# A change to a kernel

A Trainium2 kernel in raw Bass. Each change is traced through the code before it is run; then its result is given, and at the end why.

## The inputs

From the reference program:

~~~python
D_MODEL = 1024
BATCH = 1
SEQ = 512
DEPTH = 2
CTX_LEN = 256
GRID_W = 64
BLOCK = 128
WINDOW = 128
ROPE_BASE = 10000.0
EPS = 1e-6
NEG_INF = -1e30
H_A = 8
HKV_A = 2
G_A = H_A // HKV_A
HD_A = 64
SCALE_A = HD_A ** -0.5
H_B = 8
Q_LORA = 384
KV_LORA = 256
NOPE_B = 64
ROPE_B = 32
V_B = 64
SCALE_B = (NOPE_B + ROPE_B) ** -0.5
W_C = 512
CONV_K = 3
W_BRANCH = 512
IN_SIZES = (H_A * HD_A, HKV_A * HD_A, HKV_A * HD_A, W_BRANCH,
            Q_LORA, KV_LORA, ROPE_B, W_BRANCH,
            W_C, W_C, W_C, W_BRANCH,
            D_MODEL, D_MODEL, D_MODEL)
D_IN = sum(IN_SIZES)
HEAD_DIM = 64
Q_BLOCK = 128
NEG_BIG = -1e30
F_MIN = 1e-6
A_HEADS = 6
A_KV_HEADS = 2
ROPE_THETA = 10000.0
B_HEADS = 4
B_KEY_DIM = 64
B_CHUNK = 64
C_HEADS = 6
C_KV_HEADS = 2
C_BRANCHES = ((128, 1), (512, 4), (2048, 16))
D_FF = 2816
CONV_W = 3
A_W = A_HEADS * HEAD_DIM
B_W = B_HEADS * HEAD_DIM
B_K = B_HEADS * B_KEY_DIM
C_W = C_HEADS * HEAD_DIM
MIX_W = A_W + B_W + C_W
IN_W = sum(SPLITS)
def setup_inputs(seed=0):
    out = dict(first_inputs(seed))
    for name, value in second_inputs(seed + 1).items():
        if name != "x":
            out[name + "_2"] = value
    return out
def setup_inputs(seed=0):
    import zlib
    import numpy as np
    out = dict(_drawn_inputs(seed))
    spreads = {}
    factors = {'sink': 8.0,
     'g_qa': 8.0,
     'g_kva': 8.0,
     'b_ada_2': 2.681,
     'norm_g_2': 4.975,
     'a_q_norm_2': 8.0,
     'a_k_norm_2': 8.0,
     'b_out_norm_2': 8.0,
     'c_q_norm_2': 8.0,
     'c_k_norm_2': 8.0,
     'conv_b_2': 7.842}
    for name, (base, spread) in spreads.items():
        noise = np.random.default_rng([zlib.crc32(name.encode()), seed]).standard_normal(out[name].shape)
        drawn = base * np.exp(spread * noise) if base else spread * noise
        out[name] = jnp.asarray(drawn.astype(out[name].dtype))
    for name, factor in factors.items():
        out[name] = (out[name] * factor).astype(out[name].dtype)
    return out
~~~

## The kernel

This version passes the check below. Parts that the changes do not touch are left out, as marked.

~~~python
import numpy as np
import concourse.bass as bass
from concourse import mybir
from contextlib import ExitStack
F32 = mybir.dt.float32
F32R = mybir.dt.float32r
I32 = mybir.dt.int32
ALU = mybir.AluOpType
ACT = mybir.ActivationFunctionType
AX = mybir.AxisListType
P = 128
DM = 1024
KD = DM // P
SEQ = 512
CTX = 256
NT = SEQ + CTX
NXB = SEQ // P
NTB = NT // P
# ... lines 19 to 21 left out
NEG = -1e30
# ... lines 23 to 25 left out
HEADS_A, HEADS_B = 8, 8
SCALE_B = float(96) ** -0.5
# ... lines 28 to 34 left out
LEVELS = (4, 8, 16, 32, 64)
# ... lines 36 to 38 left out
    rows = []
# ... lines 40 to 63 left out
    for name, key, source, start, n in rows:
# ... lines 65 to 71 left out
VECTOR_BATCHES, COLUMN = vector_rows()
# ... lines 73 to 78 left out
def constants():
    ident = np.eye(P, dtype=np.float32)
    ones = np.ones((P, P), np.float32)
    blocks = np.kron(np.eye(2, dtype=np.float32), np.ones((64, 64), np.float32))
    def rotation(n, group):
        half = group // 2
# ... lines 85 to 90 left out
    rows = SEQ // 64
# ... lines 92 to 101 left out
    after = np.where(k <= q, 0.0, NEG).astype(np.float32)
# ... lines 103 to 109 left out
    count = np.zeros(d.shape, np.float64)
# ... lines 111 to 113 left out
    bias = [np.where(count > 0, -float(s) * np.abs(d) + np.log(np.maximum(count, 1)), NEG) for s in slopes]
    bias = np.concatenate(bias, 1)
# ... lines 116 to 131 left out
ATTENTION_ROWS = rows_of(*[("mod2", 0, c) for c in range(ATTENTION_CHUNKS)])
FEED_ROWS = rows_of(("mod2", 0, MOD2_CHUNKS - 1), *[("mod2", 1, c) for c in range(MOD2_CHUNKS)])
class Ledger:
    def __init__(self, known):
        self.known, self.events, self.count = known, {}, {}
    def up(self, sem, key=None):
        n = self.count[sem.name] = self.count.get(sem.name, 0) + 1
        if key is not None:
            assert (sem.name, key) not in self.events, (sem.name, key)
            self.events[sem.name, key] = n
        return sem, 1
    def at(self, sem, key):
        if sem.name.startswith("evacuated"):
            return self.events["use", key]
        return self.known[sem.name, key] if self.known else 1
    def slot(self, key):
        return self.events["slot", key]
def program(nc, D, out, known, stop=None):
    led = Ledger(known)
    up, at = led.up, led.at
    ctx = ExitStack()
    with ctx:
        BASE = 16544
        ctx.enter_context(nc.sbuf_tensor("arena", [P, int(ARENA_KB * 256)], F32))
        def place(name, shape, kb, dt=F32):
            return nc.alloc_sbuf_tensor_at(name, shape, dt, offset=BASE + int(kb * 1024))
# ... lines 158 to 164 left out
        MA = R0 + 48
        MACC = place("MACC", [P, KD, NT], MA)
        MH = place("MH", [P, KD, NT], MA, F32R)
        WK = MA + 24
        RAWK = WK + 60
        NRAW, NWS = 3, 2
# ... lines 171 to 173 left out
        GV = [place(f"GV{i}", [P, NT], RAWK + 28 + 3 * i) for i in range(2)]
        CK = RAWK + 34
        VEC = place("VEC", [P, VCOLS], CK)
        CK += VCOLS * 4 / 1024
        CONST = place("CONST", [P, 7 * P], CK)
        CK += 7 * P * 4 / 1024
        ROPE = place("ROPE", [P, 4 * SEQ], CK)
        CK += 8
        ident, ones, blockones, rot_a, rot_32, mask_prev, mask_next = (CONST[:, i * P:(i + 1) * P] for i in range(7))
        cos_a, sin_a, cos_b, sin_b = (ROPE[:, i * SEQ:(i + 1) * SEQ] for i in range(4))
# ... lines 184 to 195 left out
        NMAX = place("NMAX", [P, 48], CK); CK += .1875
        RSUM = place("RSUM", [P, 48], CK); CK += .1875
# ... lines 198 to 207 left out
        YHE = place("YHE", [P, 4, NT], MA + 60, F32R)
        YLE = place("YLE", [P, 4, NT], MA + 72, F32R)
        SZE = [place(f"SZE{i}", [P, NT], MA + 24 + 3 * i) for i in range(2)]
        SGE = [place(f"SGE{i}", [P, NT], MA + kb) for i, kb in enumerate((30, 45))]
        TME = [place(f"TME{i}", [P, NT], MA + 33 + 3 * i) for i in range(2)]
# ... lines 213 to 216 left out
        QNH = place("QNH", [P, 3, NT], MA, F32R)
        QNL = place("QNL", [P, 3, NT], MA + 9, F32R)
        KVNH = place("KVNH", [P, 2, NT], MA + 18, F32R)
        KVNL = place("KVNL", [P, 2, NT], MA + 24, F32R)
        KR = place("KR", [P, NT], MA + 30)
        QA = place("QA", [P, 4, NT], MA + 33)
        KA = place("KA", [P, NT], MA + 45)
        VA = place("VA", [P, NTB, P], MA + 48)
        QLRAW = place("QLRAW", [P, 5, NT], MA + 51)
        SQM = [place(f"SQM{i}", [P, NT], MA + 66 + 3 * i) for i in range(3)]
        RSTDK = place("RSTDK", [P, NT], MA + 72)
        VCH = place("VCH", [P, NT], MA + 75)
        T1a = place("T1a", [P, SEQ], MA + 78)
        YUA = place("YUA", [P, 4, NT], MA + 33)
        SA = [place(f"SA{h}", [P, 640], MA + 51 + 2.5 * h) for h in range(2)]
# ... lines 232 to 245 stand in the diff
        MSUM = [place(f"MSUM{i}", [P, CHUNK], MA + 48 + 4 * i) for i in range(2)]
        VROWS = place("VROWS", [P, len(VECTOR_BATCHES) * P], MA + 77)
        WMOD = place("WMOD", [P, FIRST_CHUNKS * KD, CHUNK], MA)
        MROWS = place("MROWS", [P, 2 * FIRST_CHUNKS, 512], R0 + 24)
        CWIDE = place("CWIDE", [P, KD, 32], R0 + 32)
        PICK = place("PICK", [P, 2], R0 + 33)
        HH2 = place("HH2", [P, KD, SEQ], R0, F32R)
# ... lines 253 to 295 left out
        psum = [ctx.enter_context(nc.psum_tensor(f"ps{g}", [P, 1024], F32)) for g in range(4)]
        def sem(name):
            return ctx.enter_context(nc.semaphore(name))
        product_ready = sem("product_ready")
# ... lines 300 to 302 left out
        w_low = sem("w_low")
# ... lines 304 to 311 left out
        x_in = [sem(f"x_in{tb}") for tb in range(NTB)]
# ... lines 313 to 322 left out
        to_pe = sem("to_pe")
# ... lines 324 to 326 left out
        pool_out = sem("pool_out")
        units = []
        block = ctx.enter_context(nc.Block())
        def n_dmas(loads):
            return sum({"w_kvb_v": 2, "w_out_2": 5, "w_branch_a": 2}.get(x[0], 1) for x in loads)
# ... lines 332 to 334 left out
            return norm_low if "h" in key else split_low
        def at_split(key):
            return known["split", key] if known else 0
        PAIRS = [(j, qb) for j in range(HEADS_2 // 2) for qb in range(NXB)]
        def pair_probs(eng, a, l, n, h):
            key = (a, l, n, "s")
            if h == 1 and a == "a":
# ... lines 342 to 347 stand in the diff
        def segs(T):
            return [(0, SEQ)] if T == SEQ else [(0, SEQ), (SEQ, CTX)]
        def tokens(l):
            return NT if l == 0 else SEQ
        def merged(b):
            return (YH, YL, SZ, SG, TM) if b == 2 else (YHE, YLE, SZE, SGE, TME)
        def latent_units(l):
            got = []
            for j in range(HEADS_B // 2):
                for qb in range(NTB if l == 0 else NXB):
                    keys = [(0, SEQ)] if qb < NXB else []
                    got.append((j, qb, keys + [(SEQ, CTX)]))
            return got
        def window_units(l):
            got = []
            for j in range(HEADS_A // 2):
                for qb in range(NTB if l == 0 else NXB):
                    own, after = [(SEQ, CTX)], []
                    if qb < NXB:
                        first = max(qb - 1, 0)
                        own = [(first * P, (qb - first + 1) * P), (SEQ, CTX)]
                        after = [((qb + 1) * P, P)] if qb < NXB - 1 else []
                    tape = 0 if 0 < qb < NXB else P
                    got.append((j, qb, own + after, tape))
            return got
# ... lines 373 to 391 left out
        def attention_rows(l, n, window=False):
            half = len(ATTENTION_ROWS) // 2
# ... lines 394 to 402 left out
        def sum_tile(chunk, v):
# ... lines 404 to 406 left out
            slot = v if chunk[0] == "mod1" else chunk[2] % 2
# ... lines 408 to 446 left out
        def _(pe):
# ... lines 448 to 450 left out
            def open_group(key, g=None):
                if g is None:
                    if group[0] % 4 == held[0]:
                        group[0] += 1
                    g = group[0] % 4
                    group[0] += 1
                led.events["slot", key] = g
                if uses[g]:
                    pe.wait_ge(evacuated[g], uses[g])
                uses[g] += 1
                led.events["use", key] = uses[g]
                return psum[g]
            def take(key, loads):
                n = len(units)
                s = sum(1 for u in units if u[2])
                units.append((key, loads, True))
                led.events["unit", key] = n
                pe.wait_ge(w_low, s + 1)
                return WH[s % NWS], WL[s % NWS]
            def given_back(key):
                led.events["unit_used", key] = led.count[product_ready.name]
            def channels(ps, unit, kt, c0, width, H, L, T, k0=0, first=True, last=True, stride=P, new=None,
                         midway=None):
                wh, wl = unit
                for k in range(kt):
                    if midway is not None and k == kt // 2:
                        midway()
                    if new is not None:
                        pe.wait_ge(low_done(new(k0 + k)), at(low_done(new(k0 + k)), new(k0 + k)))
                    w = [x[:, k * stride + c0:k * stride + c0 + width] for x in (wh, wl)]
                    for i, (a, b) in enumerate(((w[0], H), (w[0], L), (w[1], H))):
                        for t0, tn in segs(T):
                            ins = nc.tensor.matmul(ps[0:width, t0:t0 + tn], a, b[:, k0 + k, t0:t0 + tn],
                                                   start=first and k == 0 and i == 0,
                                                   stop=last and k == kt - 1 and i == 2)
                return ins
            def token_major(ps, unit, kt, width, H, L, tb, off=0, stride=P):
                wh, wl = unit
# ... lines 489 to 669 left out
            def merge(l, b, T, first=None):
                for j in range(4):
# ... lines 672 to 674 left out
                    channels(ps, unit, KD, 0, P, HH, HL, T).then_inc(*up(product_ready, key))
# ... lines 676 to 695 left out
            def first_layer(l, first):
# ... lines 697 to 702 left out
                if l == 0:
                    pe.wait_ge(vec_in, 16 * sum(vector_dmas(b) for b in VECTOR_BATCHES[1:]))
# ... lines 705 to 716 left out
                nc.tensor.matmul(ps[:, 0:SEQ], rot_32, KR[:, 0:SEQ], start=True, stop=True).then_inc(
# ... lines 718 to 736 left out
                first = take((l, "zb", 0), z_load(l, 1, 0))
# ... lines 738 to 745 left out
                for m in range(KD):
                    unit = take((l, "wo", m), [("w_o", l * DM, KD, m * P, P, P)])
                    ps = open_group((l, "o", m))
                    channels(ps, unit, KD, 0, P, MH, ML, T, new=None if m else lambda k: (l, "m", k)).then_inc(*up(product_ready, (l, "o", m)))
                    given_back((l, "wo", m))
                first = take((l + 1, "qlb", 0), qlb_load(l + 1, 0)) if l + 1 < DEPTH else \
                    take(("2", 0) + FIRST_UNITS[0], first_load(0, 0))
                sum_accumulated((l, "post"), ACC, SQ, T, first)
                return first
            def latent_sum(l, name, n, T):
                ps = open_group((l, name))
                for i in range(n):
                    pe.wait_ge(act_out, at(act_out, ((l, name), "sq", i)))
                    for t0, tn in segs(T):
                        ins = nc.tensor.matmul(ps[:, t0:t0 + tn], ones, SQM[i][:, t0:t0 + tn], start=i == 0,
# ... lines 761 to 767 stand in the diff
                    ps = open_group((l, "qr_rot", t))
                    nc.tensor.matmul(ps[:, 0:SEQ], rot_32, QRP[:, t, 0:SEQ], start=True, stop=True).then_inc(
                        *up(product_ready, (l, "qr_rot", t)))
                for t in range(2):
                    unit = take((l, "wqr", t), qr_load(l, t)) if t else first
                    ps = open_group((l, "qr", t))
# ... lines 774 to 791 stand in the diff
                    token_major(ps, unit, 2, 512, KVNH, KVNL, tb, stride=512).then_inc(
                        *up(product_ready, (l, "vb", tb)))
                given_back((l, "wv"))
# ... lines 795 to 800 stand in the diff
                        got((l, "q", j))
# ... lines 802 to 828 stand in the diff
                    for h in range(2):
                        got(("B", l, n, "t", h))
                    if n == 0:
                        for tb in range(NTB):
                            got((l, "vb", tb))
                    o = [i for i, x in enumerate(parts) if x[0] == j and x[1] <= qb * P < x[1] + x[2]][0]
                    if o >= 2 and qb * P == parts[o][1]:
                        pe.wait_ge(act_out, at(act_out, ("B", l, "sums", o - 2)))
                    c = 512 * (o % 2) + qb * P - parts[o][1]
                    blocks = window_blocks(us[n])
                    for i, b in enumerate(blocks):
                        for h in range(2):
                            ins = nc.tensor.matmul(sums[64 * h:64 * h + 64, c:c + P],
                                                   VB[:, b, (2 * j + h) * 64:(2 * j + h + 1) * 64],
                                                   PT[n % 2][h][:, i * P:(i + 1) * P],
                                                   start=i == 0, stop=i == len(blocks) - 1)
                    ins.then_inc(*up(product_ready, ("B", l, n, "o")))
                pe.wait_ge(to_pe, at(to_pe, (l, "kr")))
                sums = open_group(("B", l, "sums"), 3)
# ... lines 848 to 857 left out
            def window_attention(l):
                us, parts = window_units(l), window_sums(l)
                N = len(us)
                def scores(n):
                    j, qb, keys, _ = us[n]
                    halves = [open_group(("A", l, n, "s", h), h) for h in range(2)]
                    c = 0
                    for i, (start, m) in enumerate(keys):
                        for h in range(2):
                            hs = slice(64 * h, 64 * h + 64)
# ... lines 868 to 878 left out
                def values(n):
                    j, qb, keys, _ = us[n]
# ... lines 881 to 889 left out
                    for i, b in enumerate(blocks):
                        for h in range(2):
                            hs = slice(64 * h, 64 * h + 64)
# ... lines 893 to 961 left out
            def beside(l):
                before = None
                for name, j in BESIDE:
                    wh, wl = w_in2(l, name, j)
# ... lines 966 to 1026 left out
            def pair_attention(l, a):
                def scores(n):
                    j, qb = PAIRS[n]
                    ps = open_group((a, l, n, "s"), n % 2)
                    for h in range(2):
                        hs = slice(64 * h, 64 * h + 64)
# ... lines 1033 to 1040 left out
                def values(n):
                    j, qb = PAIRS[n]
# ... lines 1043 to 1056 left out
                    for b in range(NXB):
                        for h in range(2):
                            hs = slice(64 * h, 64 * h + 64)
# ... lines 1060 to 1081 left out
            def recurrence(l, first):
# ... lines 1083 to 1087 left out
                for s, (t, d, i) in enumerate(ITEMS):
                    if not is_cross(s):
# ... lines 1090 to 1093 left out
                        for c in range(NXB):
                            for h in range(2):
                                hs = slice(64 * h, 64 * h + 64)
# ... lines 1097 to 1103 left out
                    halves = [open_group(("2", l, "cross", s, h)) for h in range(2)]
                    for n, (q, k, _, _) in enumerate(cross_blocks(d)):
                        for h in range(2):
                            hs = slice(64 * h, 64 * h + 64)
# ... lines 1108 to 1206 left out
        def _(sp):
# ... lines 1208 to 1226 left out
            for n, (key, loads, split) in enumerate(units):
# ... lines 1228 to 1232 left out
                for load in loads:
                    source, row0, kt, col, width, stride, off, base = (*load, 0, 0)[:8]
# ... lines 1235 to 1283 left out
        for n, (key, loads, split) in enumerate(units):
# ... lines 1285 to 1287 left out
            def ahead(key, by=1):
                upto = min(w_index(key) + by, len(split_units) - 1)
                while done[0] <= upto:
                    emit(done[0])
                    done[0] += 1
            return ahead
        @block.scalar
        def _(act):
            A = nc.scalar.activation
            def split_weights(s):
                n = split_units[s]
                act.wait_ge(loaded[n % NRAW], raw_count[n])
                if s >= NWS:
                    act.wait_ge(product_ready, led.events["unit_used", units[split_units[s - NWS]][0]])
                w = units[n]
                used = used_columns(w)
                A(WH[s % NWS][:, 0:used], RAW[n % NRAW][:, 0:used], ACT.Copy).then_inc(*up(w_high))
            ahead = make_ahead(act, split_weights)
            def ready(key):
                act.wait_ge(product_ready, at(product_ready, key))
                return psum[led.slot(key)]
            def freed(key):
                return up(evacuated[led.slot(key)], key)
            def value_is_there(n_key, source=None):
                if source:
                    act.wait_ge(evacuated[led.slot(source)], at(evacuated[led.slot(source)], source))
                else:
                    act.wait_ge(split_value, at(split_value, n_key))
            def high(n_key, H, T, source=None):
                n = at_split(n_key)
                value_is_there(n_key, source)
                A(H, GV[n % 2][:, 0:T], ACT.Copy).then_inc(*up(split_high, n_key))
# ... lines 1320 to 1336 left out
            def root_columns(key, T, n):
                ps = ready(key)
                A(RCOL[:, 0:T // P], ps[:, 0:T // P], ACT.Sqrt, bias=epsb[:, 0:1], scale=1.0 / n).then_inc(*freed(key))
            def keep_wide(key, wide, T):
                ps = ready((key, "wide"))
                A(wide[:, 0:T], ps[:, 0:T], ACT.Copy).then_inc(*freed((key, "wide")))
            def root(key, T, n, rstd):
                ps = ready(key)
                A(rstd[:, 0:T], ps[:, 0:T], ACT.Sqrt, bias=epsb[:, 0:1], scale=1.0 / n).then_inc(*freed(key))
            for tb in range(NTB):
                ps = ready(("xT", tb))
                A(XT[:, :, tb * P:(tb + 1) * P], ps[:, :].rearrange("p (k t) -> p k t", t=P), ACT.Copy).then_inc(
# ... lines 1349 to 1357 left out
            A(LB[:, 8:16], LB[:, 0:8], ACT.Exp).then_inc(*up(act_out, "lb_exp"))
            def latent_attention(l):
                us, parts = latent_units(l), window_sums(l)
                N = len(us)
                for n in range(N + 3):
                    if 1 <= n <= N:
                        key = ("B", l, n - 1, "t", 0)
                        keys = window_keys(us[n - 1])
                        ps = ready(key)
                        if n >= 3:
                            act.wait_ge(product_ready, at(product_ready, ("B", l, n - 3, "o")))
                        A(PT[(n - 1) % 2][0][:, 0:keys], ps[:, 0:keys], ACT.Copy).then_inc(*freed(key))
                    if n < N:
                        keys = window_keys(us[n])
                        for h in range(2):
                            key = ("B", l, n, "s", h)
                            act.wait_ge(to_act, at(to_act, ("B", l, n, h)))
# ... lines 1375 to 1381 stand in the diff
                            act.wait_ge(product_ready, at(product_ready, ("B", l, last, "o")))
                            A(YUB[:, j, t0:t0 + tn], psum[3][:, 512 * (o % 2):512 * (o % 2) + tn], ACT.Copy).then_inc(
                                *(freed(("B", l, "sums")) if o == len(parts) - 1 else up(act_out, ("B", l, "sums", o))))
            def window_attention(l):
                us, parts = window_units(l), window_sums(l)
                N = len(us)
                for n in range(N + 3):
                    if 1 <= n <= N:
                        key = ("A", l, n - 1, "t", 0)
                        keys = window_keys(us[n - 1])
# ... lines 1392 to 1394 left out
                        A(PTA[(n - 1) % 2][0][:, 0:keys], ps[:, 0:keys], ACT.Copy).then_inc(*freed(key))
                    if n < N:
                        keys = window_keys(us[n])
                        for h in range(2):
                            key = ("A", l, n, "s", h)
                            act.wait_ge(evacuated[led.slot(key)], at(evacuated[led.slot(key)], key))
# ... lines 1401 to 1403 left out
                            A(PA[n % 2][h][:, 0:keys], SA[h][:, 0:keys], ACT.Exp, bias=NMAX[:, c:c + 1], scale=-1.0,
                              accum_out=RSUM[:, c:c + 1]).then_inc(*up(probs_ready, ("A", l, n, h)))
                    for o, (j, t0, tn, last) in enumerate(parts):
                        if last == n - 3:
                            act.wait_ge(product_ready, at(product_ready, ("A", l, last, "o")))
                            A(YUA[:, j, t0:t0 + tn], psum[3][:, 512 * (o % 2):512 * (o % 2) + tn], ACT.Copy).then_inc(
                                *(freed(("A", l, "sums")) if o == len(parts) - 1 else up(act_out, ("A", l, "sums", o))))
                act.wait_ge(to_act, at(to_act, ("A", l, "sinks")))
                A(SMALL[:, 16:16 + 2 * N], SMALL[:, 16:16 + 2 * N], ACT.Exp).then_inc(*up(act_out, ("A", l, "sinks")))
# ... lines 1413 to 1426 left out
            def gates(l, b, T):
                for m0 in range(0, KD, 2):
                    ahead((l, "wb", b, m0))
                    for m in (m0, m0 + 1):
# ... lines 1431 to 1433 left out
                        if m >= 2:
                            old = (l, "br", b, m - 2)
                            act.wait_ge(evacuated[led.slot(old)], at(evacuated[led.slot(old)], old))
# ... lines 1437 to 1441 left out
            def first_layer(l):
# ... lines 1443 to 1455 left out
                for j in range(3):
# ... lines 1457 to 1460 left out
                    A(QLRAW[:, j, 0:T], ps[:, 0:T], ACT.Copy).then_inc(*freed(key))
                for j in range(2):
# ... lines 1463 to 1465 left out
                    A(QLRAW[:, 3 + j, :], ps[:, 0:NT], ACT.Copy).then_inc(*freed(key))
                    if j == 0:
                        root((l, "qlb"), T, 384, RSTD)
                    act.wait_ge(evacuated[led.slot(key)], at(evacuated[led.slot(key)], key))
# ... lines 1470 to 1475 left out
                A(KR[:, :], ps[:, 0:NT], ACT.Copy).then_inc(*freed(key))
# ... lines 1477 to 1480 left out
                A(VCH[:, :], ps[:, 0:NT], ACT.Copy).then_inc(*freed(key))
                for j in range(2):
                    high((l, "kvn", j), KVNH[:, j, :], NT)
                for j in range(5):
# ... lines 1485 to 1489 left out
                    A(dst, ps[:, 0:Tj], ACT.Copy, scale=0.125 if j < 4 else 1.0).then_inc(*freed(key))
                    if j == 0:
                        key = (l, "va")
                        ps = ready(key)
                        A(VA[:, :, :].rearrange("p b v -> p (b v)"), ps[:, 0:NT], ACT.Copy).then_inc(*freed(key))
                window_attention(l)
                for t in range(2):
                    key = (l, "qr", t)
                    ahead((l, "wqr", t))
# ... lines 1499 to 1512 stand in the diff
                    A(VB[:, tb, :], ps[:, 0:512], ACT.Copy).then_inc(*freed(key))
                latent_attention(l)
                merge(l, 1, T)
                merge(l, 0, T)
                for j in range(4):
                    key = (l, "cc", j)
                    ahead(key)
                    ps = ready(key)
                    if j:
                        act.wait_ge(evacuated[led.slot((l, "uc", j - 1))],
                                    at(evacuated[led.slot((l, "uc", j - 1))], (l, "uc", j - 1)))
                    A(CU[:, 0:T], ps[:, 0:T], ACT.Copy).then_inc(*freed(key))
# ... lines 1525 to 1529 left out
                for m in range(KD):
# ... lines 1531 to 1536 left out
                    for s, (t0, tn) in enumerate(segs(T)):
# ... lines 1538 to 1564 left out
            def beside_attention(l, a, n):
                if a == "a" and n == 0:
# ... lines 1567 to 1569 left out
                    A(HSUM[:, 56:64], ps[:, 0:8], ACT.Sqrt, bias=epsb[:, 0:1], scale=1.0 / 64).then_inc(*freed(key))
                    act.wait_ge(product_ready, at(product_ready, ("2", l, "b", 1, "sum")))
                    key = ("2", l, "b", "sum")
                    A(HSUM[:, 64:80], psum[led.slot(key)][:, 0:16], ACT.Sqrt, bias=epsb[:, 0:1],
                      scale=1.0 / 64).then_inc(*freed(key))
# ... lines 1575 to 1580 left out
            def pair_attention(l, a):
                N = len(PAIRS)
                for n in range(N + 3):
                    beside_attention(l, a, n)
                    if 1 <= n <= N:
# ... lines 1586 to 1589 left out
                        A(PT2[(n - 1) % 2][0][:, :], ps[:, 0:512], ACT.Copy).then_inc(*freed(key))
                    if n < N:
                        key = (a, l, n, "s")
                        for h in range(2):
                            if a == "c" and h == 1:
                                act.wait_ge(evacuated[led.slot(key)], at(evacuated[led.slot(key)], key))
# ... lines 1596 to 1601 left out
                            ins = A(P2[n % 2][h][:, :], src, ACT.Exp, bias=NMAX[:, c:c + 1],
                                    scale=-1.0 if a == "c" else 1.0, accum_out=RSUM[:, c:c + 1])
                            ins.then_inc(*(freed(key) if a == "a" and h else up(probs_ready, (a, l, n, h))))
                    if n >= 6 and (n - 6) % NXB == 0:
                        j = (n - 6) // NXB
                        act.wait_ge(product_ready, at(product_ready, (a, l, NXB * j + 3, "o")))
                        A(YU2[:, j, :], pair_sums(j), ACT.Copy).then_inc(*up(act_out, (a, l, "sums", j)))
# ... lines 1609 to 1623 left out
            def beside_kept(l, name, j):
# ... lines 1625 to 1633 left out
                else:
                    A(SS2[j % 2], halved(ps[:, 0:SEQ]), ACT.Square).then_inc(*up(act_out, ("2", l, a, j, "sq")))
                    A(QN2[a][:, j, :], ps[:, 0:SEQ], ACT.Copy,
                      scale=vec(f"{a}_q_norm_2" if j < 3 else f"{a}_k_norm_2", l)).then_inc(*freed(key))
# ... lines 1638 to 1654 left out
            def exponentials(l, s):
# ... lines 1656 to 1672 left out
                else:
                    half = LEVELS[i]
# ... lines 1675 to 1708 left out
            def second_layer(l):
# ... lines 1710 to 1727 left out
                for j in range(KF):
                    for s in range(2):
# ... lines 1730 to 1736 left out
                        A(U[:, :], ps[:, 0:SEQ], ACT.Identity, bias=vec("conv_b", l, c),
                          scale=vec("conv2", (l, 1), c)).then_inc(*up(act_out, ("2", l, "u", j, s)))
# ... lines 1739 to 1754 left out
            for tb in range(NXB):
                key = ("outT", tb)
                ps = ready(key)
                A(XOUT[:, tb, :], ps[:, 0:DM], ACT.Copy).then_inc(*up(act_out, key))
        @block.gpsimd
        def _(pool):
            def split_weights(s):
                n = split_units[s]
                pool.wait_ge(w_high, s + 1)
                if s >= NWS:
                    pool.wait_ge(product_ready, led.events["unit_used", units[split_units[s - NWS]][0]])
                used = used_columns(units[n])
                nc.gpsimd.tensor_tensor(WL[s % NWS][:, 0:used], RAW[n % NRAW][:, 0:used],
                                        WH[s % NWS][:, 0:used].bitcast(F32), ALU.subtract).then_inc(*up(w_low))
            ahead = make_ahead(pool, split_weights)
            def low(key, L, H, T):
                n = at_split(key)
                pool.wait_ge(split_high, at(split_high, key))
                nc.gpsimd.tensor_tensor(L, GV[n % 2][:, 0:T], H.bitcast(F32), ALU.subtract).then_inc(
# ... lines 1774 to 1783 left out
            def first_layer(l):
# ... lines 1785 to 1788 left out
                    ahead((l, "kvlb", j))
                for j in range(3):
                    low((l, "qn", j), QNL[:, j, 0:T], QNH[:, j, 0:T], T)
                ahead((l, "krb", 0))
                ahead((l, "vch", 0))
                for j in range(2):
                    low((l, "kvn", j), KVNL[:, j, :], KVNH[:, j, :], NT)
                for j in range(5):
# ... lines 1797 to 1804 stand in the diff
                        ahead((l, Z1[b], j), 2 if j < 3 else 1)
                        low((l, "y", b, j), YLE[:, j, 0:T], YHE[:, j, 0:T], T)
                    gates(l, b, T)
                for j in range(4):
                    for name in ("cc", "uc", "bc", "zc"):
                        ahead((l, name, j), 2 if name == "zc" else 1)
                    low((l, "y", 2, j), YL[:, j, 0:T], YH[:, j, 0:T], T)
# ... lines 1812 to 1818 left out
            def clear_diagonal(l, td):
# ... lines 1820 to 1823 left out
                nc.gpsimd.memset(DIAG[td % 2][:, :], 0.0).then_inc(*up(pool_out, ("2", l, "clear", td)))
# ... lines 1825 to 1860 left out
        def _(dve):
            V = nc.vector
            def ready(key):
                dve.wait_ge(product_ready, at(product_ready, key))
                return psum[led.slot(key)]
            def freed(key):
                return up(evacuated[led.slot(key)], key)
            def own(key):
                dve.wait_ge(evacuated[led.slot(key)], at(evacuated[led.slot(key)], key))
            def step(ins, key=None):
                s, _ = up(dve_step, key)
                ins.then_inc(s, 1)
                dve.wait_ge(s, led.count[s.name])
            def value(key):
# ... lines 1875 to 1878 left out
                if n >= 2:
                    done = low_done(split_n[n - 2])
                    dve.wait_ge(done, sum(1 for i in range(n - 1) if low_done(split_n[i]) is done))
# ... lines 1882 to 1884 left out
            def add_square(key, i, n, acc, sq, T):
# ... lines 1886 to 1891 left out
                else:
                    ins.then_inc(*up(to_pe, key))
                    dve.wait_ge(to_pe, led.count[to_pe.name])
# ... lines 1895 to 1900 left out
            def apply_norm(keys, x, scale, shift, rstd, H, L, T, rows=None):
# ... lines 1902 to 1910 left out
                for k in range(KD):
# ... lines 1912 to 1918 left out
                    else:
                        ins.then_inc(*valued(keys[k]))
                        dve.wait_ge(split_value, led.count[split_value.name])
# ... lines 1922 to 1929 left out
            V.tensor_reduce(PICK[:, :], ident.rearrange("p (g r) -> p r g", g=4)[:, 0:2, :], AX.X, ALU.add).then_inc(
# ... lines 1931 to 1961 left out
            def modulation_rows(rows):
                for chunk, k in rows:
# ... lines 1964 to 1974 left out
                    dve.wait_ge(dve_step, led.count[dve_step.name])
                    dve.wait_ge(mod_summed, led.count[mod_summed.name])
            def modulation_biases(rows):
                for chunk in completed(rows):
# ... lines 1979 to 1991 left out
                    dve.wait_ge(dve_step, led.count[dve_step.name])
            def first_modulation():
# ... lines 1994 to 2001 left out
                bias = VEC[:, COLUMN["b_mod", 0]:COLUMN["b_mod", 0] + n]
                step(V.tensor_tensor(MOD1[0][:, 0:n, 0], got[:, :, 0], bias, ALU.add))
                V.tensor_tensor(MOD1[0][:, 0:n, 1], got[:, :, 1], bias, ALU.add).then_inc(*freed(key))
                own(key)
            def rotate(key, x, cos, sin, temp, done):
                ps = ready(key)
                step(V.tensor_tensor(temp[:, :], ps[:, 0:SEQ], sin, ALU.mult))
                V.tensor_tensor(x, x, cos, ALU.mult).then_inc(*freed(key))
# ... lines 2010 to 2015 stand in the diff
                rotate((l, "qa_rot", j), x, cos_a, sin_a, T1a, (l, "qa", j))
            def pair_gate(l, b, j, T):
                key = (l, "yN", b, j)
                sz, yu = merged(b)[2][j % 2], (YUA, YUB)[b]
                ps = ready(key)
                own((l, Z1[b], j))
                if j == 0:
# ... lines 2023 to 2027 left out
                dve.wait_ge(split_value, led.count[split_value.name])
            def latent_attention(l):
                us = latent_units(l)
                N = len(us)
                for n in range(N + 1):
                    if n < N:
                        keys = window_keys(us[n])
                        for h in range(2):
                            ps = ready(("B", l, n, "s", h))
                            V.tensor_reduce(NMAX[:, 2 * n + h:2 * n + h + 1], ps[:, 0:keys], AX.X, ALU.max,
                                            negate=True).then_inc(*up(to_act, ("B", l, n, h)))
                    if n >= 1:
                        key = ("B", l, n - 1, "t", 1)
                        keys = window_keys(us[n - 1])
                        ps = ready(key)
                        if n >= 3:
                            dve.wait_ge(product_ready, at(product_ready, ("B", l, n - 3, "o")))
                        V.tensor_copy(PT[(n - 1) % 2][1][:, 0:keys], ps[:, 0:keys]).then_inc(*freed(key))
# ... lines 2046 to 2048 left out
                V.reciprocal(RINVB[:, 0:2 * N], RSUM[:, 0:2 * N]).then_inc(*up(to_pe, ("B", l, "inv")))
            def window_attention(l):
# ... lines 2051 to 2057 left out
                for n in range(N + 1):
                    if n < N:
                        j, qb, _, tape = us[n]
                        keys = window_keys(us[n])
                        for h in range(2):
# ... lines 2063 to 2067 left out
                            V.tensor_tensor_reduce(SA[h][:, 0:keys], ps[:, 0:keys], TAPE[:, tape:tape + keys], -1.0,
                                                   NSINK[:, low:low + 1], ALU.add, ALU.min,
                                                   NMAX[:, 2 * n + h:2 * n + h + 1]).then_inc(*freed(key))
                    if n >= 1:
                        key = ("A", l, n - 1, "t", 1)
                        keys = window_keys(us[n - 1])
# ... lines 2074 to 2076 left out
                        V.tensor_copy(PTA[(n - 1) % 2][1][:, 0:keys], ps[:, 0:keys]).then_inc(*freed(key))
# ... lines 2078 to 2118 left out
            def first_layer(l):
# ... lines 2120 to 2140 left out
                dve.wait_ge(split_value, led.count[split_value.name])
# ... lines 2142 to 2144 left out
                    gv = value((l, "kvn", j))
                    ins = V.scalar_tensor_tensor(gv[:, :], QLRAW[:, 3 + j, :], vec("g_kva", l, j), RSTDK[:, :],
                                                 ALU.mult, ALU.mult)
                    ins.then_inc(*valued((l, "kvn", j)))
                dve.wait_ge(split_value, led.count[split_value.name])
                own((l, "krb", 0))
                rotate((l, "kr_rot"), KR[:, 0:SEQ], cos_b, sin_b, T1a, (l, "kr"))
# ... lines 2152 to 2160 stand in the diff
                        pair_gate(l, b, j, T)
                        if l and b and j == 0:
                            modulation_biases(ATTENTION_ROWS[len(ATTENTION_ROWS) // 2:])
                    gates(l, b, T)
                for j in range(4):
                    ends = [0, SEQ + 1] + ([SEQ + 2, NT + 3] if T == NT else [])
                    for e in ends:
# ... lines 2168 to 2193 left out
                    dve.wait_ge(split_value, led.count[split_value.name])
# ... lines 2195 to 2225 left out
            def turn2(l, j):
# ... lines 2227 to 2235 left out
                dve.wait_ge(to_pe, led.count[to_pe.name])
# ... lines 2237 to 2264 left out
            def pair_attention(l, a):
                N = len(PAIRS)
                for n in range(N + 1):
                    if n < N:
                        j, qb = PAIRS[n]
# ... lines 2270 to 2494 left out
~~~

## The check

Each version is built for the chip and then run in the instruction-level simulator with its race detector on. The run must end, and the outputs must be finite and agree with the reference within bounds. A version can fail by a data race, a semaphore race, a deadlock, NaN or inf, wrong values, a read of memory that it has not written, or a refusal by the build. The simulator fills memory that was never written with NaN and refuses most reads of bytes that still belong to an earlier tile.

## Change 1, to the kernel above

~~~diff
--- before.py
+++ after.py
@@ -232,14 +232,14 @@
         PA = [[place(f"PA{i}{h}", [P, 640], MA + 56 + 5 * i + 2.5 * h) for h in range(2)] for i in range(2)]
         PTA = [[place(f"PTA{i}{h}", [P, 640], MA + 66 + 5 * i + 2.5 * h) for h in range(2)] for i in range(2)]
         TAPE = place("TAPE", [P, 640], MA + 76)
-        QNP = place("QNP", [P, 4, NT], MA + 48)
-        QRP = place("QRP", [P, 2, NT], MA + 60)
-        KNP = place("KNP", [P, 4, NT], MA + 66)
+        QS = place("QS", [P, HEADS_B, NT], MA + 48)
+        KS = [place(f"KS{h}", [P, NT], MA + kb) for h, kb in enumerate((0, 3, 6, 9, 12, 15, 45, 30))]
+        QRP = place("QRP", [P, 2, NT], MA + 72)
         T1 = place("T1", [P, SEQ], MA + 78)
-        VB = place("VB", [P, NTB, 512], MA)
+        VB = place("VB", [P, NTB, 512], MA + 72)
         YUB = place("YUB", [P, 4, NT], MA + 48)
-        PR = [[place(f"PR{i}{h}", [P, NT], MA + (78, 24)[i] + 3 * h) for h in range(2)] for i in range(2)]
-        PT = [[place(f"PT{i}{h}", [P, NT], MA + 12 + 6 * i + 3 * h) for h in range(2)] for i in range(2)]
+        PRS = [[place(f"PRS{i}{h}", [P, NT], RAWK + 12 + 4 * i + 8 * h) for h in range(2)] for i in range(NWS)]
+        PT = [[place(f"PT{i}{h}", [P, NT], MA + 18 + 6 * i + 3 * h) for h in range(2)] for i in range(2)]
         CU = place("CU", [P, NT], WK + 24)
         ZP = place("ZP", [P, NT + 4], WK + 27)
         CV = place("CV", [P, NT], WK + 31)
@@ -342,6 +342,18 @@
                 eng.wait_ge(evacuated[led.slot(key)], at(evacuated[led.slot(key)], key))
             else:
                 eng.wait_ge(probs_ready, at(probs_ready, (a, l, n, h)))
+        probs_slot = {}
+        def latent_probs(l, n, h):
+            return PRS[probs_slot[l]][h] if n % 2 else GV[h]
+        def nope_rows(head):
+            return slice(64 * (head % 2), 64 * (head % 2) + 64)
+        def rope_group(head):
+            return (2, 1, 3, 0)[head % 4]
+        def rope_rows(head):
+            return slice(32 * rope_group(head), 32 * rope_group(head) + 32)
+        def empty_rows(head):
+            g = rope_group(head) ^ 1
+            return slice(32 * g, 32 * g + 32)
         def vec(name, key, i=0):
             c = COLUMN[name, key] + i
             return VEC[:, c:c + 1]
@@ -761,7 +773,8 @@
                                                stop=i == n - 1)
                 ins.then_inc(*up(product_ready, (l, name)))
             def qr_load(l, t):
-                return [("w_qb", l * 384, 3, (4 * t + i) * 96 + 64, 32, P, 32 * i) for i in range(4)]
+                order = sorted(range(4 * t, 4 * t + 4), key=rope_group)
+                return [("w_qb", l * 384, 3, head * 96 + 64, 32, P, 32 * i) for i, head in enumerate(order)]
             def latent_projections(l, T, first):
                 def rotate_q(t):
                     got((l, "qr", t))
@@ -774,18 +787,21 @@
                     channels(ps, unit, 3, 0, P, QNH, QNL, T, new=None if t else lambda k: (l, "qn", k)).then_inc(
                         *up(product_ready, (l, "qr", t)))
                     given_back((l, "wqr", t))
+                for t in range(2):
+                    unit = take((l, "wq", t), [("w_qb", l * 384, 3, (4 * t + i) * 96, 64, 256, 64 * i) for i in range(4)])
+                    for j in (2 * t, 2 * t + 1):
+                        ps = open_group((l, "q", j))
+                        channels(ps, unit, 3, P * (j % 2), P, QNH, QNL, T, stride=256).then_inc(
+                            *up(product_ready, (l, "q", j)))
+                        if j % 2 == 0:
+                            rotate_q(t)
+                    given_back((l, "wq", t))
+                unit = take((l, "wk"), [("w_kvb", l * 256, 2, head * P, 64, 512, 64 * head) for head in range(HEADS_B)])
                 for j in range(4):
-                    unit = take((l, "wqk", j), [("w_qb", l * 384, 3, (2 * j + i) * 96, 64, P, 64 * i) for i in range(2)] +
-                                [("w_kvb", l * 256, 2, (2 * j + i) * P, 64, P, 64 * i, 384) for i in range(2)])
-                    ps = open_group((l, "q", j))
-                    channels(ps, unit, 3, 0, P, QNH, QNL, T).then_inc(*up(product_ready, (l, "q", j)))
-                    if j < 2:
-                        rotate_q(j)
                     ps = open_group((l, "k", j))
-                    wh, wl = unit
-                    channels(ps, (wh[:, 384:], wl[:, 384:]), 2, 0, P, KVNH, KVNL, NT,
+                    channels(ps, unit, 2, P * j, P, KVNH, KVNL, NT, stride=512,
                              new=None if j else lambda k: (l, "kvn", k)).then_inc(*up(product_ready, (l, "k", j)))
-                    given_back((l, "wqk", j))
+                given_back((l, "wk"))
                 unit = take((l, "wv"), [("w_kvb_v", l * 256, 2, 0, 512, 512)])
                 for tb in range(NTB):
                     ps = open_group((l, "vb", tb))
@@ -795,6 +811,7 @@
             def latent_attention(l):
                 us, parts = latent_units(l), window_sums(l)
                 N = len(us)
+                probs_slot[l] = sum(1 for u in units if u[2]) % NWS
                 def scores(n):
                     j, qb, keys = us[n]
                     if n and us[n - 1][0] != j or n == 0:
@@ -802,27 +819,23 @@
                         got((l, "k", j))
                         if j % 2 == 0:
                             pe.wait_ge(to_pe, at(to_pe, (l, "qr", j // 2)))
-                    halves = [open_group(("B", l, n, "s", h), h) for h in range(2)]
-                    qs, c = slice(qb * P, (qb + 1) * P), 0
-                    for i, (start, m) in enumerate(keys):
-                        for h in range(2):
-                            hs = slice(64 * h, 64 * h + 64)
-                            nc.tensor.matmul(halves[h][:, c:c + m], QNP[hs, j, qs], KNP[hs, j, start:start + m],
-                                             start=True, stop=False)
-                        for h in range(2):
-                            g = 32 * ((2 * j + h) % 4)
-                            ins = nc.tensor.matmul(halves[h][:, c:c + m], QRP[g:g + 32, j // 2, qs],
-                                                   KR[g:g + 32, start:start + m], start=False, stop=True,
-                                                   tile_position=(g, 0))
-                            if i == len(keys) - 1:
-                                ins.then_inc(*up(product_ready, ("B", l, n, "s", h)))
-                        c += m
+                            pe.wait_ge(pool_out, at(pool_out, (l, "empty", j // 2)))
+                        if j == 0:
+                            pe.wait_ge(to_pe, at(to_pe, (l, "kr", "kept")))
+                    qs = slice(qb * P, (qb + 1) * P)
+                    for h in range(2):
+                        half, c = open_group(("B", l, n, "s", h), h), 0
+                        for start, m in keys:
+                            ins = nc.tensor.matmul(half[:, c:c + m], QS[:, 2 * j + h, qs], KS[2 * j + h][:, start:start + m],
+                                                   start=True, stop=True)
+                            c += m
+                        ins.then_inc(*up(product_ready, ("B", l, n, "s", h)))
                 def transposes(n, h):
                     key = ("B", l, n, "s", h)
                     pe.wait_ge(evacuated[led.slot(key)], at(evacuated[led.slot(key)], key))
                     ps = open_group(("B", l, n, "t", h), 2)
                     for b in range(window_keys(us[n]) // P):
-                        ins = nc.tensor.transpose(ps[:, b * P:(b + 1) * P], PR[n % 2][h][:, b * P:(b + 1) * P], ident)
+                        ins = nc.tensor.transpose(ps[:, b * P:(b + 1) * P], latent_probs(l, n, h)[:, b * P:(b + 1) * P], ident)
                     ins.then_inc(*up(product_ready, ("B", l, n, "t", h)))
                 def values(n):
                     j, qb, keys = us[n]
@@ -1375,7 +1388,7 @@
                             if n >= 2:
                                 act.wait_ge(product_ready, at(product_ready, ("B", l, n - 2, "t", h)))
                             c = 2 * n + h
-                            A(PR[n % 2][h][:, 0:keys], psum[led.slot(key)][:, 0:keys], ACT.Exp, bias=NMAX[:, c:c + 1],
+                            A(latent_probs(l, n, h)[:, 0:keys], psum[led.slot(key)][:, 0:keys], ACT.Exp, bias=NMAX[:, c:c + 1],
                               accum_out=RSUM[:, c:c + 1]).then_inc(*freed(key))
                     for o, (j, t0, tn, last) in enumerate(parts):
                         if last == n - 3:
@@ -1499,14 +1512,26 @@
                     ps = ready(key)
                     A(QRP[:, t, 0:T], ps[:, 0:T], ACT.Copy, scale=SCALE_B).then_inc(*freed(key))
                 for j in range(4):
-                    ahead((l, "wqk", j))
+                    if j % 2 == 0:
+                        ahead((l, "wq", j // 2))
                     key = (l, "q", j)
                     ps = ready(key)
-                    A(QNP[:, j, 0:T], ps[:, 0:T], ACT.Copy, scale=SCALE_B).then_inc(*freed(key))
+                    for head in (2 * j, 2 * j + 1):
+                        rows = nope_rows(head)
+                        ins = A(QS[rows, head, 0:T], ps[rows, 0:T], ACT.Copy, scale=SCALE_B)
+                    ins.then_inc(*freed(key))
+                ahead((l, "wk"))
+                for j in range(4):
                     key = (l, "k", j)
                     ps = ready(key)
-                    A(KNP[:, j, :], ps[:, 0:NT], ACT.Copy).then_inc(*freed(key))
+                    if j == 3:
+                        act.wait_ge(to_pe, at(to_pe, (l, "kr", "kept")))
+                    for head in (2 * j, 2 * j + 1):
+                        rows = nope_rows(head)
+                        ins = A(KS[head][rows, :], ps[rows, 0:NT], ACT.Copy)
+                    ins.then_inc(*freed(key))
                 ahead((l, "wv"))
+                act.wait_ge(to_pe, at(to_pe, (l, "qr", 1)))
                 for tb in range(NTB):
                     key = (l, "vb", tb)
                     ps = ready(key)
@@ -1797,8 +1822,16 @@
                     ahead((l, "qa", j))
                 for t in range(2):
                     ahead((l, "wqr", t))
-                for j in range(4):
-                    ahead((l, "wqk", j))
+                last = len(window_units(l)) - 1
+                pool.wait_ge(product_ready, at(product_ready, ("A", l, last, "o")))
+                for t in range(2):
+                    pool.wait_ge(w_low, led.count[w_low.name])
+                    for head in range(4 * t, 4 * t + 4):
+                        nc.gpsimd.memset(QS[empty_rows(head), head, 0:T], 0.0).then_inc(
+                            *up(pool_out, (l, "empty", t) if head % 4 == 3 else None))
+                        pool.wait_ge(pool_out, led.count[pool_out.name])
+                    ahead((l, "wq", t))
+                ahead((l, "wk"))
                 ahead((l, "wv"))
                 for b in (1, 0):
                     for j in range(4):
@@ -2010,6 +2043,22 @@
                 own(key)
                 V.tensor_tensor(x, x, temp[:, :], ALU.add).then_inc(*up(to_pe, done))
                 dve.wait_ge(to_pe, led.count[to_pe.name])
+            def latent_keys(l, head):
+                rows = slice(64, P) if head % 2 == 0 else slice(0, 64)
+                return V.tensor_copy(KS[head][rows, :], KR[rows, :])
+            def rotate_q(l, t, T):
+                key, x = (l, "qr_rot", t), QRP[:, t, 0:SEQ]
+                ps = ready(key)
+                step(V.tensor_tensor(T1[:, :], ps[:, 0:SEQ], sin_b, ALU.mult))
+                V.tensor_tensor(x, x, cos_b, ALU.mult).then_inc(*freed(key))
+                own(key)
+                for head in range(4 * t, 4 * t + 4):
+                    rows = rope_rows(head)
+                    ins = V.tensor_tensor(QS[rows, head, 0:SEQ], QRP[rows, t, 0:SEQ], T1[rows, :], ALU.add)
+                    if T > SEQ:
+                        ins = V.tensor_copy(QS[rows, head, SEQ:T], QRP[rows, t, SEQ:T])
+                ins.then_inc(*up(to_pe, (l, "qr", t)))
+                dve.wait_ge(to_pe, led.count[to_pe.name])
             def rotate_a(l, j):
                 own((l, "qa", j))
                 x = QA[:, j, 0:SEQ] if j < 4 else KA[:, 0:SEQ]
@@ -2152,9 +2201,14 @@
                 for j in range(5):
                     rotate_a(l, j)
                 window_attention(l)
+                latent_keys(l, HEADS_B - 2)
                 for t in range(2):
                     own((l, "qr", t))
-                    rotate((l, "qr_rot", t), QRP[:, t, 0:SEQ], cos_b, sin_b, T1, (l, "qr", t))
+                    rotate_q(l, t, T)
+                dve.wait_ge(product_ready, at(product_ready, (l, "q", 3)))
+                for head in range(HEADS_B - 2):
+                    ins = latent_keys(l, head)
+                ins.then_inc(*up(to_pe, (l, "kr", "kept")))
                 latent_attention(l)
                 for b in (1, 0):
                     for j in range(4):
~~~

### Trace

1. The diff, hunk by hunk.
- Placement: QNP/KNP give way to QS (MA+48..72) and eight KS tiles; QRP moves to 72, VB to 72..84, PT to 18..30. PR becomes GV (even n) or PRS at RAWK+12+4i+8h (odd n).
- Helpers: `latent_probs`, `nope_rows`, `rope_group`, `rope_rows`, `empty_rows`.
- PE projections: `qr_load` order; units `wq` 0/1 and `wk` replace four `wqk`.
- PE attention: `probs_slot`, one K=128 matmul per key run, new waits on `pool_out` and `to_pe`.
- Act: exp target, half-partition evacuations, waits on "kept" and (qr,1).
- Pool: eight memsets per layer, `pool_out` keys, a wait on the last window product.
- DVE: `latent_keys`, a new `rotate_q`, and a wait on (q,3).

2. Row algebra. `rope_group` is 2,1,3,0 for head%4 = 0..3.
- Head 0: nope 0-63, rope 64-95, empty 96-127.
- Head 1: nope 64-127, rope 32-63, empty 0-31.
- Head 2: rope 96-127, empty 64-95.
- Head 3: rope 0-31, empty 32-63.
All 128 rows are covered once. KS holds two KR copies in its non-nope half, and the removed code read KR at all four groups, so KR is a fourfold copy. The empty half multiplies zeros by finite values. `qr_load` sorts heads as 3,1,0,2 at rows 0,32,64,96, which matches `rope_rows`. The values agree with the old two-matmul sum.

3. Weight columns. `wq`: `k*256 + P*(j%2)`, width 128, heads at 64*i; for j=3 that is columns 128..255, heads 6 and 7. Total 768. `wk`: `k*512 + P*j`, total 1024, the same size as `wv`. `used_columns` is left out, but `wv` already needs 1024 columns. Matmul outputs are 512 and 256 columns, at c=0 and c=512, one bank each.

4. Do QS writes hit live window data? QS 48..72 covers VA, SA, PA and most of PTA. Pool memsets follow `pool.wait_ge(product_ready, at(product_ready, ("A", l, last, "o")))`, with last = N-1, so transposes and value products are over. SA was read by the exps that those products depend on. Act writes QS and QRP after its own window loop, which waited for that product. DVE writes rope rows after `own((l, "qr", t))`. The three writers use disjoint partitions. The DVE tail of the window attention is left out, so nothing is claimed of it.

5. QRP 72..78 lies on PTA[1][1] and TAPE 76..78.5. TAPE's last read is the DVE `tensor_tensor_reduce`; act's exp waits for its `freed(key)` before the copy of QRP. T1 lies on TAPE's tail, and DVE is reader and writer; its `own((l, "qr", t))` waits for act's copy of QRP, which follows act's wait for that `freed(key)`.

6. KS0..5 at 0..18 lie on QNH/QNL. DVE copies follow the wait on (q,3), the last product that reads QNH/QNL. Act's KS0 write follows k 0, a later product; the Trainium skill's tensor engine page says matmuls complete in program order. KS6 at 45 is KA: `latent_keys(l, 6)` follows DVE's `ready` on the last window scores, so KA is no longer read.

7. KS7 is KR itself. Act overwrites rows 64-127 with head 7's nope keys at j==3. Does a copy still need those rows? Heads 0,2,4,6 read KR rows 64-127; "kept" is incremented by head 5's copy, behind all of them in the DVE queue, and act waits for it. Head 7 keeps KR rows 0-63, already rotated. That closes it.

8. rotate_q on DVE: `step` orders T1; x*cos is followed by `own(key)`; the adds read equal partitions, so one quadrant. `to_pe` rises on the last instruction, and for T=768 that is the context copy, behind the adds. The next t writes T1 only after `dve.wait_ge(to_pe, ...)`.

9. VB 72..84 over QRP and T1: act waits for (qr,1), after which neither is read; qr_rot 1 was finished before DVE could use it. PT 18..30 over KVNH/KVNL: act passed all six vb products before PT, and DVE's PT writes wait for a transpose later still.

10. Exp targets. GV before n=0: pool's low of kvn 1 read it; the k products waited for that low, and act waited for k. Reuse at n=2 waits for ("t",h) of n-2. After attention, the `yN` product precedes the next GV write.

11. PRS[i] appears to be the WH[i]/WL[i] bytes (slots of 4 KiB, 12..28; their places are left out). Which slot is free? `ahead((l, "wv"))` with by=1 also splits the following unit, zb 0. If zb 0 is taken only after attention, `probs_slot` names the slot of wk, where zb 0 is already split, and exps would destroy it. If `first = take((l, "zb", 0), ...)` runs first, the count names wv's slot. The call order is left out. The result is called `first` and `merge` has a `first=None` parameter, the form used for wqr 0 ahead of `latent_projections(l, T, first)`. That makes sense only with work between take and use. With zb 0 taken, wv's slot was last read by the vb products, which act waited for. The next split into it comes in merge, behind act's wait for the last "o"; pool follows `w_high`.

12. YUB 48..60 equals QS heads 0..3. YUB[0] columns 0..511 are written after unit 3 and read as queries by units 0..3 only; columns 512..767 after unit 5. YUB[j] always lands on a head of a finished pair, j ≤ 2j+1. No clash.

13. Deadlock. PSUM order: qr0, qr1, q0, rot0, q1, q2, rot1, q3, k0..k3, vb. Act at k3 waits for kept; DVE needs rot0, rot1 and q3, all issued before k3. Split of wq 1 waits for qr 1, of wk for q 1, of wv for q 3, of zb 0 for k 3; act evacuates enough before each. Pool's new wait needs only window work, and its `w_low` and `pool_out` waits are on its own increments. No cycle.

14. Semaphores and legality. `pool_out` is raised by pool, each increment of the new memsets followed by a wait; printed `to_pe` increments are DVE's. The partition starts 0/32/64/96 and the 64-row halves are ordinary; pool touches only SBUF. RSUM uses 48 columns for N=24. VB ends at MA+84 = RAWK.

15. Weighing. Every printed overlap closes. The riskiest access is the exp into PRS, odd n, closed by `probs_slot[l] = sum(1 for u in units if u[2]) % NWS` together with act's waits on vb, provided zb 0 is taken before attention. The forecast is a pass; the remaining doubt is that unseen order and the modulation work beside the attention.

Verdict before the run: it passes the check (chance of passing: 82 in 100).

### Result

The version read memory that it had not written, or went out of bounds.

~~~text
RuntimeError: Attempt to read data for sbuf tensor KS7_142 (id: 100) accessed memory that's potentially conflicting with
  - KR_111 (line 157, 
~~~

## Trying a fix

The message refuses a read through `KS7_142` (id 100), because its bytes may conflict with `KR_111`, whose allocation stands at line 157, the return of `place`; the rest is cut. The change places `KS7` at MA+30, where `KR` already lies. `latent_keys` fills heads 0 to 6 only, and act writes just rows 64-127 of `KS[7]`. Rows 0-63 were last written under the name `KR`. The score matmul then reads `KS[2 * j + h][:, start:start + m]` on all 128 rows, for head 7 at j = 3. Step 7 checked the order and the values, both of which hold, but not that two tensors own the bytes. A repair that keeps this one matmul on all 128 rows needs one tensor for both halves. Using `KR` itself as the eighth entry needs no further space, copy or wait. No other printed pair of tensors passes data this way.

~~~diff
--- before.py
+++ after.py
@@ -234,5 +234,5 @@
         TAPE = place("TAPE", [P, 640], MA + 76)
         QS = place("QS", [P, HEADS_B, NT], MA + 48)
-        KS = [place(f"KS{h}", [P, NT], MA + kb) for h, kb in enumerate((0, 3, 6, 9, 12, 15, 45, 30))]
+        KS = [place(f"KS{h}", [P, NT], MA + kb) for h, kb in enumerate((0, 3, 6, 9, 12, 15, 45))] + [KR]
         QRP = place("QRP", [P, 2, NT], MA + 72)
         T1 = place("T1", [P, SEQ], MA + 78)
~~~

`KR` has the shape, dtype and offset that `KS7` had, so addresses, values and semaphore counts stay as they were. Rows 0-63 and 64-127 are now written and read through one tensor, and act still overwrites the upper half only after "kept". No space is added. What remains is a fault that the early stop hid, most likely the choice of `PRS` slot, which rests on where zb 0 is taken in left-out lines. A pass is more likely. Chance of passing: 82 in 100.

The patched version passed the check.

The run confirms that the two names on one address were the fault reported, and that the `PRS` choice, which the forecast still doubted, passes the check. The patch only quiets the check: `KR` has the shape, dtype and offset of `KS7`, so the same instructions touch the same bytes. It gives up nothing of the change. The patched version was not run on a chip.

## Why change 1 failed

The rule, from the stated check, is that most reads are refused where bytes still belong to another tensor, whatever values they hold. Before the change the score matmul read `KR[g:g + 32, start:start + m]` under the name that wrote it. By the code, a chip reads the same bytes either way, and the wait on `(l, "kr", "kept")` orders the copies before the overwrite; only the checker objects. The failing version on a chip: not run.

The trace in hindsight. Step 7 is where it went wrong. It says "KS7 is KR itself", but the printed `place(f"KS{h}", ...)` makes a separate tensor. The step treated an equal address as an equal tensor. It then checked only the order of copies against the overwrite, and concluded "Head 7 keeps KR rows 0-63", without asking under which name those rows were written and read.

Step 15 repeats the error with "Every printed overlap closes". It also ranked the exp into `PRS` as the riskiest access, though the patched version passes with that access unchanged, so the fault was not there.

Step 5 lists the overlaps of `QRP` incompletely: `PTA[1][0]`, at MA+71 to MA+73.5, also reaches into its place at MA+72. That gap did not cause this failure.

To carry over. When a change places a second named tensor at the address of a live one and relies on the old contents, list for every partition who writes it under the new name before the first read; equal bytes do not satisfy a checker that tracks ownership per tensor.
